# A change to a kernel

A Trainium2 kernel in raw Bass. Each change is traced through the code before it is run; then its result is given, and at the end why.

## The inputs

From the reference program:

~~~python
D_MODEL = 1024
BATCH = 1
SEQ = 256
DEPTH = 1
D_MIX = D_MODEL
HEAD_DIM = 64
G_WIDTH = D_MIX // 4
R_WIDTH = 3 * D_MIX // 8
M_WIDTH = D_MIX - G_WIDTH - R_WIDTH
G_HEADS = G_WIDTH // HEAD_DIM
R_HEADS = R_WIDTH // HEAD_DIM
M_HEADS = M_WIDTH // HEAD_DIM
CHUNK = 128
W_LORA = 64
A_LORA = 64
G_LORA = 128
CONV_K = 3
G_PROJ = 2 * G_WIDTH
R_PROJ = 3 * R_WIDTH + W_LORA + A_LORA + G_LORA
M_PROJ = 4 * M_WIDTH + 4 * M_HEADS
P_IN = G_PROJ + R_PROJ + M_PROJ
N_EXPERTS = 32
TOP_K = 4
D_FF = D_MODEL
SWIGLU_LIMIT = 7.0
SWIGLU_ALPHA = 1.702
MOE_BLOCK = 256
LN_EPS = 1e-5
RWKV_GN_EPS = 64e-5
DEEPNORM_ALPHA = (2 * DEPTH) ** 0.25
DEEPNORM_BETA = (8 * DEPTH) ** -0.25
kernel_name = 'hybrid_gmlp_rwkv7_mlstm_moe_encoder'
~~~

The reference program's inputs, by name, type and shape:

~~~text
x: float32 [1, 256, 1024]
w_in: float32 [1, 1024, 3480]
gmlp_ln_g: float32 [1, 256]
gmlp_ln_b: float32 [1, 256]
gmlp_ws: float32 [1, 4, 128, 128]
gmlp_bs: float32 [1, 4, 128]
rwkv_mu: float32 [1, 2, 1408]
rwkv_w0: float32 [1, 2, 384]
rwkv_w2: float32 [1, 2, 64, 384]
rwkv_a0: float32 [1, 2, 384]
rwkv_a2: float32 [1, 2, 64, 384]
rwkv_g2: float32 [1, 128, 384]
rwkv_k_k: float32 [1, 384]
rwkv_k_a: float32 [1, 384]
rwkv_r_k: float32 [1, 6, 64]
rwkv_ln_g: float32 [1, 384]
rwkv_ln_b: float32 [1, 384]
mlstm_conv_w: float32 [1, 3, 768]
mlstm_conv_b: float32 [1, 768]
mlstm_gate_b: float32 [1, 24]
mlstm_ln_g: float32 [1, 384]
w_out: float32 [1, 1024, 1024]
ln1_g: float32 [1, 1024]
ln1_b: float32 [1, 1024]
router_w: float32 [1, 1024, 32]
router_b: float32 [1, 32]
exp_w1: float32 [1, 32, 1024, 2048]
exp_b1: float32 [1, 32, 2048]
exp_w2: float32 [1, 32, 1024, 1024]
exp_b2: float32 [1, 32, 1024]
ln2_g: float32 [1, 1024]
ln2_b: float32 [1, 1024]
~~~

## The kernel

This version passes the check below. Parts that the changes do not touch are left out, as marked.

~~~python
import numpy as np
import concourse.bass as bass
from concourse import mybir
from contextlib import ExitStack
P = 128
D = 1024
S = 256
KD = D // P
NCH = S // P
HD = 64
RH = 6
RW = RH * HD
NP = RH // 2
# ... lines 14 to 23 left out
LEVELS = (1, 2, 4, 8, 16, 32, 64)
NL = len(LEVELS)
KAPPA = float(np.exp(-0.5))
ALPHA = 2.0 ** 0.25
LN_EPS = 1e-5
GN_EPS = 64e-5
BIG = 1e30
C_ID, C_TRI0, C_ONES, C_IOTA = 0, P, 2 * P, 3 * P
NKEEP = 4 * P
# ... lines 33 to 38 stand in the diff
NCONST = C_SELM + RH * P
def constants():
    c = np.zeros((P, NCONST), np.float32)
    i = np.arange(P)
    row, col = i[:, None], i[None, :]
    c[:, C_ID:C_ID + P] = row == col
    c[:, C_TRI0:C_TRI0 + P] = row < col
    c[:, C_BONE:C_BONE + P] = row // HD == col // HD
    for d in range(2):
        before = (row < col) if d == 0 else (row > col)
# ... lines 49 to 58 stand in the diff
    c[:, C_ONES:C_ONES + P] = 1.0
    c[:, C_IOTA:C_IOTA + P] = np.arange(P)[None, :] % SLOTS
    return c
ROWS = {}
# ... lines 63 to 68 left out
T_TILES = ([("C", 0, "v", 2), ("C", 128, "wa", 0), ("C", 256, "gd", 0)]
# ... lines 70 to 74 left out
NT = len(T_TILES)
# ... lines 76 to 79 left out
def encoder_kernel(nc, t, out, dbg=None):
# ... lines 81 to 86 left out
    with ctx:
        def sem(name):
            return ctx.enter_context(nc.semaphore(name))
# ... lines 90 to 93 left out
        bank = [ctx.enter_context(nc.psum_tensor(f"bank{i}", [P, 512], f32)) for i in range(8)]
# ... lines 95 to 101 left out
        def view(o, *shape):
            n = int(np.prod(shape))
            a = pool_t[:, o:o + n]
            names = "abcd"[:len(shape)]
            if len(shape) == 1:
                return a
            return a.rearrange(f"p ({' '.join(names)}) -> p {' '.join(names)}",
                               **{k: v for k, v in zip(names[1:], shape[1:])})
        def rview(slot, o, *shape):
            n = int(np.prod(shape))
            a = ring[:, slot * SLOT + o:slot * SLOT + o + n]
            names = "abcd"[:len(shape)]
            if len(shape) == 1:
                return a
            return a.rearrange(f"p ({' '.join(names)}) -> p {' '.join(names)}",
                               **{k: v for k, v in zip(names[1:], shape[1:])})
        def pview(b, o, *shape):
            n = int(np.prod(shape))
            a = bank[b][:, o:o + n]
            names = "abcd"[:len(shape)]
            if len(shape) == 1:
                return a
            return a.rearrange(f"p ({' '.join(names)}) -> p {' '.join(names)}",
                               **{k: v for k, v in zip(names[1:], shape[1:])})
# ... lines 126 to 129 left out
        o_xT = carve(2048)
        xT = view(o_xT, KD, S)
# ... lines 132 to 140 left out
        gam = view(carve(2 * NP), NP, 2)
# ... lines 142 to 150 left out
        o_si1 = carve((NP - 1) * 2 * 2 * S)
# ... lines 152 to 155 left out
        kk = view(o_kk, NP, S)
        g2 = view(carve(RW), RW)
        own = view(carve(11), 11)
        top[0] = o_even + SLOT + KD * NE + NE + 2 * KD - NP * S
        rT = view(carve(768), NP, S)
        bon = view(carve(768), NP, S)
        o_m = top[0]
        o_kT = carve(768)
        kT = view(o_kT, NP, S)
        o_vT = carve(768)
        vT = view(o_vT, NP, S)
# ... lines 167 to 171 left out
        wbuf = view(carve(512), 2, 4, HD)
# ... lines 173 to 189 left out
        kkraw = rview(4, 0, NP, S)
        kksq = rview(4, 768, NP, S)
# ... lines 192 to 194 left out
        row0 = view(o_grp, 2, S)
        row1 = view(o_kT, 2, S)
        row2 = view(o_grp + 512, 2, S)
# ... lines 198 to 207 stand in the diff
        def prep_buffers(o):
            return {name: rview(o, 512 * i, 2, S) for i, name in
                    enumerate(("srel", "exc", "inc", "inv", "kdir", "tmpk"))} | {
                        name: rview(o, 3072 + S * i, S) for i, name in enumerate(("rrk", "kka", "kds"))}
        prep_ = [prep_buffers(slot) for slot in (2, 3, 2)]
        ar_, kt_, bt_ = [], [], []
        for o in (2048, 0):
            ar_.append(rview(4, o, 2, NCH, 2, P))
            kt_.append(rview(4, o + 1024, 2, NCH, P))
            bt_.append(rview(4, o + 1536, 2, NCH, P))
        ar_.append(view(o_si, 2, NCH, 2, P))
        kt_.append(rview(3, 1536, 2, NCH, P))
        bt_.append(rview(3, 2560, 2, NCH, P))
        wout = [rview(h, 0, KD, 512) for h in range(2)]
        top[0] = o_even + SLOT
        assert o_cst == o_xT + SLOT
# ... lines 224 to 257 left out
        w1s = [rview(s, 0, 2, 2 * F) for s in (2, 3, 5, 4)]
        w2s = [rview(h, 0, 4, D) for h in range(2)]
        assert top[0] + SLOT <= POOLN
        w1x = [view(o, 2, 2 * F) for o in (POOLN - SLOT, o_even, o_xT, o_cst)]
        ident = kst[:, C_ID:C_ID + P]
# ... lines 263 to 265 left out
        def scan_const(o, n):
            return cst[:, o - NKEEP:o - NKEEP + n]
        bones = scan_const(C_BONE, P)
        hsel = scan_const(C_HSEL, 2)
        def mask_nq(d):
            return scan_const(C_MASK2 + 3 * P * d, 256)
        def mask_mp(d):
            return scan_const(C_MASK2 + 3 * P * d + P, 256)
        def tri(d, inclusive):
            return scan_const(C_MASK2 + 3 * P * d + P * inclusive, P)
        def gmask(n):
            return scan_const(C_GM + n * P, P)
        def part(a, n, late):
            return a.rearrange("p j (b two m) -> p two (j b) m", two=2, m=LEVELS[n])[:, late]
# ... lines 280 to 293 stand in the diff
            return pcol[:, ROWS[name] + i:ROWS[name] + i + 1]
        LNO = {"gg": (0, GW), "gb": (GW, GW), "rg": (2 * GW, RW), "rb": (2 * GW + RW, RW),
               "mg": (2 * GW + 2 * RW, RW)}
        def wide(a, n):
            return a.unsqueeze(1).broadcast_to([P, n] + list(a.shape[1:]))
# ... lines 299 to 317 left out
        s_proj = sem("proj_tile_done")
        s_base = sem("proj_tile_read_by_act")
# ... lines 320 to 331 left out
        s_ops = sem("scan_operands_ready")
        s_bon = sem("bonus_products_ready")
        s_prod = sem("products_done")
        s_prev = sem("products_evacuated")
        s_nqf = sem("key_products_done")
# ... lines 337 to 342 stand in the diff
        s_a = sem("level_product_done")
        s_g = sem("level_product_masked")
        s_xn = sem("level_update_done")
# ... lines 346 to 365 left out
        s_de = sem("decay_factors_done")
# ... lines 367 to 444 left out
        def _(sp):
            def load_piece(p):
                _, n, slot = PIECES[p]
                sp.dma_start(rview(slot, 0, KD * n), t["w_in_" + p]).then_inc(s_piece[p], 16)
# ... lines 449 to 451 left out
            sp.dma_start(rview(slot, 0, KD * P), t["w_in_C"][:, 0:KD * P]).then_inc(s_first, 16)
            sp.dma_start(xT[:, 4:8], x_T[:, 4:8]).then_inc(s_xT[1], 16)
            sp.dma_start(rview(slot, KD * P, KD * (n - P)), t["w_in_C"][:, KD * P:]).then_inc(s_piece["C"], 16)
# ... lines 455 to 461 left out
            sp.wait_ge(s_proj, NT)
            load_piece("G")
            sp.wait_ge(s_proj, NT + 2)
            load_piece("H")
            sp.wait_ge(s_proj, NT + 4)
            sp.dma_start(wout[0], w_out[:, :, 0:512]).then_inc(s_wout, 16)
            sp.wait_ge(s_proj, NT + 6)
# ... lines 469 to 508 left out
            sp.wait_ge(s_ops, NP)
            load_slot(0, 2, False)
            load_slot(1, 1, True)
            sp.wait_ge(s_o, NP - 1)
            load_slot(0, 3, False)
            sp.wait_ge(s_o, NP)
            load_slot(0, 0, False)
            sp.wait_ge(s_ot, NP)
# ... lines 517 to 540 left out
            for n in range(4):
# ... lines 542 to 545 left out
                c, cols = n // 2, slice(512 * (n % 2), 512 * (n % 2) + 512)
                sp.dma_start(out_d[:, c, cols], x_tok[:, c, cols]).then_inc(s_out, 16)
            sp.wait_ge(s_out, 16 * 4)
        @block.scalar
        def _(act):
# ... lines 551 to 558 left out
            def base_of(i):
                act.wait_ge(s_proj, i + 1)
                if i >= 2:
                    act.wait_ge(s_shift, i - 1)
                piece, col, kind, j = T_TILES[i]
                if i < NR:
# ... lines 565 to 568 left out
                    A(base[:, i % 2], bank[i % 4][:, 0:S], ACT.Copy, scale=own[:, m:m + 1]).then_inc(s_base, 1)
                else:
                    A(base[:, i % 2], bank[i % 4][:, 0:S], ACT.Identity, bias=par("cb", j),
                      scale=par("cw", 6 + j)).then_inc(s_base, 1)
# ... lines 573 to 602 left out
            A(vtok[:, 0], bank[4][:, 0:RW], ACT.Copy)
            A(vtok[:, 1], bank[5][:, 0:RW], ACT.Copy).then_inc(s_vev, 1)
# ... lines 605 to 607 left out
            A(gate_r[:, 0], bank[6][:, 0:RW], ACT.Copy)
            A(gate_r[:, 1], bank[7][:, 0:RW], ACT.Copy).then_inc(s_vev, 1)
# ... lines 610 to 617 left out
            def key_scales(pt):
# ... lines 619 to 621 left out
                A(b["rrk"], rT[:, pt], ACT.Copy, scale=par("rk", pt))
                A(b["kka"], kT[:, pt], ACT.Copy, scale=par("ka", pt)).then_inc(s_ksc, 1)
# ... lines 624 to 630 left out
            def token_values(j):
                act.wait_ge(s_proj, NT + j + 1)
                A(mv[:, j, :, 0:HD], bank[(NT + j) % 4][:, 0:RW].rearrange("p (h e) -> p h e", h=RH),
                  ACT.Copy).then_inc(s_base, 1)
            def out_gates(j):
                act.wait_ge(s_proj, NT + j + 1)
                b = bank[(NT + j) % 4]
                A(osig[:, j - 2], b[:, 0:RW], ACT.Sigmoid)
                A(gt[:, j - 2], b[:, RW:RW + 24], ACT.Copy).then_inc(s_base, 1)
# ... lines 640 to 645 stand in the diff
            decay_exps(0)
            token_values(0)
            decay_exps(1)
            token_values(1)
# ... lines 650 to 655 left out
            gelu(4)
            nc.scalar.preload_act_table_set("natural_log_exp_and_others")
            act.wait_ge(s_grow, 1)
# ... lines 659 to 664 stand in the diff
                act.wait_ge(s_mb, h + 1)
                if h:
                    act.wait_ge(s_pt, h)
                else:
                    act.wait_ge(s_gcol, 2)
                for d, col, sc, t0, n in ((0, 0, 0, 0, S), (0, S, 1, P, P), (1, 0, 0, 0, P), (1, P, 1, 0, S)):
                    last = A(ebuf[:, d, col:col + n], bank[3][:, S * d + t0:S * d + t0 + n], ACT.Relu,
                             bias=gcolm[:, d, sc, h:h + 1])
                last.then_inc(s_arg, 1)
            def factors(h):
                act.wait_ge(s_arg, h + 1)
# ... lines 676 to 701 stand in the diff
                            A(emt, emt, ACT.Exp, scale=-1.0).then_inc(s_gcev, 1)
                        args(2 * pt)
                    if n == 4:
# ... lines 705 to 711 left out
                for step in range(2):
                    for d in range(2):
                        c = d if step == 0 else 1 - d
                        act.wait_ge(s_w, 4 * pt + 2 * step + d + 1)
                        A(wbuf[:, d, c::2], pview(4 * d, 0, 2, HD), ACT.Copy).then_inc(s_wev, 1)
                    if step == 0:
                        factors(2 * pt + 1)
                    for d in range(2):
                        c = d if step == 0 else 1 - d
                        act.wait_ge(s_u, 4 * pt + 2 * step + d + 1)
                        A(ubuf[:, d, c::2], pview(4 * d + 2, 256, 4, HD)[:, c::2], ACT.Copy).then_inc(s_uev, 1)
                    if step == 0:
                        for d in range(2):
                            act.wait_ge(s_h, 2 * pt + d + 1)
                            for h in range(2):
                                hp = slice(HD * h, HD * h + HD)
                                last = A(hst[hp, d, hp], bank[4 * d][hp, 0:HD], ACT.Copy, scale=gam[hp, pt, d:d + 1])
                            last.then_inc(s_hev, 1)
                act.wait_ge(s_o, pt + 1)
                A(oT, pview(3, 0, NCH, P), ACT.Copy).then_inc(s_oTe, 1)
                if pt < NP - 1:
                    identities()
            for g in range(3):
                act.wait_ge(s_gT, g + 1)
                A(xT[:, 2 * g:2 * g + 2, :], pview(g, 0, 2, S), ACT.Copy).then_inc(s_gTe, 1)
# ... lines 737 to 739 left out
            A(xT[:, 6:8, :], pview(3, 0, 2, S), ACT.Copy).then_inc(s_gTe, 1)
# ... lines 741 to 747 left out
            def turned_back(n):
                act.wait_ge(s_x1t, n + 1)
                c, q = n // 2, n % 2
                A(xT[:, 4 * q:4 * q + 4, P * c:P * c + P], pview(n, 0, 4, P), ACT.Copy).then_inc(s_x1e, 1)
# ... lines 752 to 761 left out
            A(xsr, bank[7][:, :], ACT.Copy).then_inc(s_xsr, 1)
            act.wait_ge(s_gtr2, 1)
            A(xs, pview(7, 0, 4, P), ACT.Copy).then_inc(s_xs, 1)
            act.wait_ge(s_moe, 2)
            npass = act.value_load(npass_i[0:1, 0:1], min_val=1, max_val=MAXPASS)
            with act.Fori(0, npass) as p:
                with act.Fori(0, NE) as e:
# ... lines 769 to 772 left out
                    A(xsr, bank[7][:, :], ACT.Copy).then_inc(s_xsr, 1)
                    act.wait_ge(s_gts, it + 1)
                    A(gT, bank[6][:, 0:S], ACT.Copy).then_inc(s_gtev, 1)
                    act.wait_ge(s_htr, it + 1)
                    A(hT, pview(4, 0, 4, P), ACT.Copy).then_inc(s_htev, 1)
                    act.wait_ge(s_gtr2, it + 2)
                    A(xs, pview(7, 0, 4, P), ACT.Copy).then_inc(s_xs, 1)
                    act.wait_ge(s_w2, it * 2 + 2)
                    A(ysb, bank[6][:, :], ACT.Copy).then_inc(s_yev, 1)
            nc.scalar.preload_act_table_set("natural_log_exp_and_others")
            act.wait_ge(s_eps, 1)
            for c in range(NCH):
                act.wait_ge(s_var2, NCH + c + 1)
                v = mvar[:, c, 1:2]
                A(small[:, 22 + c:23 + c], mvar[:, c, 0:1], ACT.Copy, scale=-1.0).then_inc(s_ach, 1)
# ... lines 788 to 793 left out
            A(small[:, 23:24], small[:, 23:24], ACT.Copy, scale=mvar[:, 1, 1:2]).then_inc(s_ach, 1)
# ... lines 795 to 798 left out
        def _(pe):
            mm = nc.tensor.matmul
            tr = nc.tensor.transpose
# ... lines 802 to 806 left out
            def bank_free(i):
                if i >= 4:
                    if i - 4 < NT:
                        pe.wait_ge(s_shift, i - 3)
                    else:
                        pe.wait_ge(s_base, i - 3)
            def t_tile(i):
                p, col, _, _ = T_TILES[i]
# ... lines 815 to 825 left out
                last.then_inc(s_proj, 1)
            def tok_tile(j):
# ... lines 828 to 835 left out
                last.then_inc(s_proj, 1)
# ... lines 837 to 861 left out
            mm(bank[7][:, 0:S], bones, kf[:, 512:768], start=True, stop=True).then_inc(s_ss, 1)
# ... lines 863 to 865 left out
            for c in range(NCH):
                for pt in range(NP):
                    last = tr(bank[4 + c][:, P * pt:P * pt + P], vT[:, pt, P * c:P * c + P], ident)
# ... lines 869 to 873 left out
            for c in range(NCH):
                last = mm(bank[6 + c][:, 0:RW], gd[:, P * c:P * c + P], g2, start=True, stop=True)
# ... lines 876 to 878 left out
            pe.wait_ge(s_base, NT + 4)
            pe.wait_ge(s_vev, 1)
            for k in range(4):
                for c in range(NCH):
                    last = tr(bank[4 + k // 2][0:RH, S * (k % 2) + P * c:S * (k % 2) + P * c + P],
                              gt[:, c, RH * k:RH * k + RH], ident)
            last.then_inc(s_gtr, 1)
            tok_tile(5)
            def m_rows(h):
                if h:
                    pe.wait_ge(s_pt, h)
                for d in range(2):
                    last = mm(bank[3][:, S * d:S * d + S], scan_const(C_SELM + P * h, P)[0:RH],
                              row1[0:RH, d], start=True, stop=True)
                last.then_inc(s_mb, 1)
            def scores(h):
                pe.wait_ge(s_arg, h + 1)
                hp = slice(HD * (h % 2), HD * (h % 2) + HD)
                for sc in range(NCH):
                    last = mm(bank[3][:, S * sc:S * sc + S], qk[hp, 3 + h // 2, P * sc:P * sc + P], qk[hp, h // 2],
                              start=True, stop=True)
                last.then_inc(s_sc, 1)
            def weigh(h):
# ... lines 902 to 905 left out
                nd = pview(7, 0, 2, NCH, 65)
                for d, c, parts in ((0, 0, ((0, 0),)), (0, 1, ((0, P), (1, S))),
                                    (1, 0, ((0, 0), (1, P))), (1, 1, ((1, S),))):
                    for n, (sc, col) in enumerate(parts):
                        last = mm(nd[:, d, c], pbuf[:, d, col:col + P], mv[:, sc, h], start=(n == 0),
                                  stop=(n == len(parts) - 1))
                last.then_inc(s_pv, 1)
            def gate_cols():
                pe.wait_ge(s_grow, 2)
                for kind, r in ((0, row3), (1, row0)):
                    for d in range(2):
                        for c in range(NCH):
                            i = 12 * (2 * kind + d) + RH * c
                            tr(bank[7][:, i:i + RH], r[0:RH, d, P * c:P * c + P], ident[0:RH, 0:RH])
            def scans_turned(pt, b):
# ... lines 921 to 923 left out
                for c in range(NCH):
                    last = tr(bank[b][:, P * c:P * c + P], oT[:, c], ident)
                last.then_inc(s_ot, 1)
            def bonus_sums(pt):
                if pt:
                    pe.wait_ge(s_oev, pt)
                pe.wait_ge(s_bon, pt + 1)
# ... lines 931 to 937 stand in the diff
            pe.wait_ge(s_one, 1)
            pe.wait_ge(s_msk_c, 16)
            for pt in range(NP):
                ar, kt, bt = ar_[pt], kt_[pt], bt_[pt]
                pe.wait_ge(s_ops, pt + 1)
                for d in range(2):
                    for c in range(NCH):
                        for a in (1, 0):
                            for h in range(2):
                                hp = slice(HD * h, HD * h + HD)
# ... lines 948 to 950 left out
                                last = mm(bank[4 * d + h][:, o:o + P], lhs, rhs, start=True, stop=True)
                                if c == 1 and a == 0:
                                    last.then_inc(s_prod, 1)
                def key_products(d):
                    if d and pt:
# ... lines 956 to 961 stand in the diff
                            last = mm(pview(key_bank(pt, d, h), 0, 2, 256)[:, c], kt[hp, d, c],
                                      ar[hp, d, c].rearrange("p a t -> p (a t)"), start=True, stop=True)
                            if c == 1:
# ... lines 965 to 990 stand in the diff
                    weigh(2 * pt - 1)
                    neighbours(0)
                    key_products(1)
# ... lines 994 to 996 left out
                for n in range(1, NL):
                    for d in range(2):
                        if n == 1 and d == 1:
# ... lines 1000 to 1013 stand in the diff
                        for g in range(4):
                            last = mm(pview(3, P * g, NCH, HD), wsT[:, g], gel[:, :, GW + HD * g:GW + HD * g + HD],
                                      start=True, stop=True)
# ... lines 1017 to 1030 left out
                    if n == 2:
                        pe.wait_ge(s_nqe, 4 * pt + 4)
                        if pt == NP - 1:
# ... lines 1034 to 1037 left out
                for step in range(2):
                    for d in range(2):
                        c = d if step == 0 else 1 - d
                        if step == 1:
                            pe.wait_ge(s_hev, 2 * pt + d + 1)
                        w = bank[4 * d]
                        if step == 1:
                            mm(w[:, 0:P], ar[:, d, c, 0], hst[:, d], start=True, stop=False)
                        for h in range(2):
                            last = mm(w[:, HD * h:HD * h + HD], nqT[:, d, 2 * h + c, 0:P], v_of(c, h), start=(step == 0),
                                      stop=(step == 0 or h == 1))
                        last.then_inc(s_w, 1)
                    if step == 0:
                        weigh(2 * pt)
                    for d in range(2):
                        c = d if step == 0 else 1 - d
# ... lines 1054 to 1062 stand in the diff
                            pe.wait_ge(s_uev, 4 * pt + d + 1)
                            for h in range(2):
                                hp = slice(HD * h, HD * h + HD)
                                mm(bank[4 * d][hp, 0:HD], bktok[:, d, 0, hp], ubuf[:, d, 2 * h + d], start=True, stop=False)
                                last = mm(bank[4 * d][hp, 0:HD], bktok[:, d, 1, hp], v_of(d, h), start=False, stop=True)
# ... lines 1068 to 1071 left out
                for c in range(NCH):
                    for d in range(2):
                        for h in range(2):
                            j = 2 * h + c
                            mm(bank[3][HD * h:HD * h + HD, P * c:P * c + P], ubuf[:, d, j], mp[:, d, 0, j],
                               start=(d == 0), stop=False)
                        for h in range(2):
                            j = 2 * h + c
                            mm(bank[3][HD * h:HD * h + HD, P * c:P * c + P], v_of(c, h), nqT[:, d, j, P:2 * P],
                               start=False, stop=False)
                    last = mm(bank[3][:, P * c:P * c + P], hst[:, 1 - c], ar[:, 1 - c, c, 1], start=False, stop=True)
                last.then_inc(s_o, 1)
            def turn_group(g):
                pe.wait_ge(s_grp, 7 if g == 3 else 5)
                for n, k in enumerate(OUT_ORDER[g]):
                    for c in range(NCH):
                        last = tr(pview(g, 0, 2, S)[:, n, P * c:P * c + P], grp[:, c, P * k:P * k + P], ident)
                last.then_inc(s_gT, 1)
            def out_proj(c, hf, ks):
                for k in ks:
                    last = mm(bank[4 + 2 * c + hf][:, :], xT[:, k, P * c:P * c + P],
# ... lines 1093 to 1095 left out
            def turn_sum(n):
                c, q = n // 2, n % 2
                for k in range(4):
                    last = tr(pview(n, 0, 4, P)[:, k], x_tok[:, c, P * (4 * q + k):P * (4 * q + k + 1)], ident)
                last.then_inc(s_x1t, 1)
            def logits(c, q):
                pe.wait_ge(s_x1e, 2 * c + q + 1)
                for k in range(4 * q, 4 * q + 4):
                    last = mm(bank[4 + c][:, 0:NE], xT[:, k, P * c:P * c + P], rwg[:, 0, k], start=(k == 0),
# ... lines 1105 to 1107 left out
            def residual(c):
                pe.wait_ge(s_x1, c + 1)
                for hf in range(2):
                    mm(bank[2 * c + hf][:, :], al_id, x_tok[:, c, 512 * hf:512 * hf + 512], start=True, stop=False,
                       skip_group_check=True)
            pe.wait_ge(s_wout, 32)
            weigh(2 * NP - 1)
            scans_turned(NP - 1, 6)
# ... lines 1116 to 1122 left out
            mm(bank[2][:, 0:2 * NE], ones, rsum.rearrange("p a e -> p (a e)"), start=True, stop=True).then_inc(s_rwb, 1)
# ... lines 1124 to 1131 left out
            pe.wait_ge(s_oev, NP)
# ... lines 1133 to 1154 left out
            mm(total, ones, msk[:, 1], start=False, stop=True).then_inc(s_pos, 1)
# ... lines 1156 to 1167 left out
            def combine(c, stop, done=None):
                for hf in range(2):
                    hp = slice(SLOTS * hf, SLOTS * hf + SLOTS)
                    last = mm(bank[2 * c + hf][:, :], gT[hp, P * c:P * c + P], ysb[hp, :], start=False, stop=stop,
                              skip_group_check=True)
# ... lines 1173 to 1181 left out
            def expert(it, turn, odd, final):
# ... lines 1183 to 1204 left out
                for c in range(NCH):
                    last = tr(bank[6][:, P * c:P * c + P], gsel[:, c], ident)
                last.then_inc(s_gts, 1)
                pe.wait_ge(s_ht, it + 1)
                for j in range(4):
                    last = tr(pview(4, 0, 4, P)[:, j], hr[:, j:j + 509:4], ident)
# ... lines 1211 to 1217 left out
                for k in range(KD):
# ... lines 1219 to 1222 left out
                    for hf in range(2):
                        last = mm(bank[6][SLOTS * hf:SLOTS * hf + SLOTS, :],
# ... lines 1225 to 1249 left out
        def _(pool):
# ... lines 1251 to 1258 left out
            def mask_factors(h):
                pool.wait_ge(s_de, h + 1)
                for d in range(2):
                    diag = ebuf[:, d].rearrange("p (b t) -> p b t", b=3)[:, 0::2]
                    last = nc.gpsimd.tensor_tensor(diag, diag, tri(d, 1).unsqueeze(1).broadcast_to([P, 2, P]), ALU.mult)
                last.then_inc(s_dm, 1)
            def step(ins):
                psteps[0] += 1
# ... lines 1267 to 1287 stand in the diff
            pool.wait_ge(s_grp, 7)
            nc.gpsimd.memset(gT, 0.0).then_inc(s_zero, 1)
            nc.gpsimd.memset(ysb, 0.0).then_inc(s_yev, 1)
            pool.wait_ge(s_x1, NCH)
            pool.dma_start(lnr, ln_rows[:, 2:4]).then_inc(s_late2, 16)
# ... lines 1293 to 1295 left out
            step(nc.gpsimd.tensor_tensor(xe, xe, lnr[:, 0, 512:1024], ALU.mult))
            nc.gpsimd.tensor_tensor(xe, xe, lnr[:, 1, 512:1024], ALU.add).then_inc(s_finp, 1)
        @block.vector
        def _(dve):
# ... lines 1300 to 1328 left out
            def shifted(i):
                dve.wait_ge(s_base, i + 1)
# ... lines 1331 to 1345 left out
            for j in range(NP):
# ... lines 1347 to 1355 left out
            for i in range(13, NT):
# ... lines 1357 to 1388 left out
            def prep_operands(pt):
# ... lines 1390 to 1400 left out
                last.then_inc(s_ops, 1)
# ... lines 1402 to 1408 left out
            dve.wait_ge(s_ops, 1)
# ... lines 1410 to 1417 left out
            dve.wait_ge(s_ops, NP)
# ... lines 1419 to 1446 left out
            def gmlp_out():
                dve.wait_ge(s_gmix, 1)
                for g in range(4):
                    last = V.scalar_tensor_tensor(grp[:, :, HD * g:HD * g + HD], pview(3, P * g, NCH, HD), par("bs", g),
                                                  gel[:, :, HD * g:HD * g + HD], ALU.add, ALU.mult)
                group_done(last)
            def args(h):
# ... lines 1454 to 1456 left out
                for d, col, sc, t0, n in ((0, 0, 0, 0, S), (0, S, 1, P, P), (1, 0, 0, 0, P), (1, P, 1, 0, S)):
                    last = V.tensor_scalar(ebuf[:, d, col:col + n], bank[3][:, S * d + t0:S * d + t0 + n],
                                           gcolm[:, d, sc, h:h + 1], 0.0, ALU.add, ALU.max)
                last.then_inc(s_arg, 1)
            def weights(h):
# ... lines 1462 to 1465 left out
                for d, col, src, n in ((0, 0, 0, S), (0, S, S + P, P), (1, 0, 0, P), (1, P, S, S)):
                    last = V.tensor_tensor(pbuf[:, d, col:col + n], ebuf[:, d, col:col + n], bank[3][:, src:src + n], ALU.mult)
                last.then_inc(s_pt, 1)
            def divide(h):
# ... lines 1470 to 1472 left out
                nd = pview(7, 0, 2, NCH, 65)
# ... lines 1474 to 1485 left out
            def scans_out(pt, b):
                dve.wait_ge(s_ot, pt + 1)
                V.tensor_copy(orw, pview(b, 0, NCH, 2, HD)).then_inc(s_oev, 1)
# ... lines 1489 to 1505 left out
            for pt in range(NP):
                def masked(d, n):
                    dve.wait_ge(s_a, 12 * pt + 2 * n + d - 1)
                    V.tensor_tensor(gm[:, d], pview(4 * d, 0, 2, P), wide(gmask(n), 2), ALU.mult).then_inc(s_g, 1)
                def key_products(d, h):
                    dve.wait_ge(s_nqf, 4 * pt + 2 * d + h + 1)
                    V.tensor_tensor(nqT[:, d, 2 * h:2 * h + 2], pview(key_bank(pt, d, h), 0, 2, 256),
                                    wide(mask_nq(d), 2), ALU.mult).then_inc(s_nqe, 1)
                for d in range(2):
                    near = scan_const(C_X1 + P * d, P).bitcast(i32)
                    dve.wait_ge(s_yid, 2 * pt + d + 1)
# ... lines 1517 to 1523 stand in the diff
                        key_products(0, 1)
                        key_products(0, 0)
                    elif d == 0:
# ... lines 1527 to 1531 left out
                for n in range(1, NL):
                    for d in range(2):
                        masked(d, n)
                    if n == 1:
# ... lines 1536 to 1540 left out
                        if pt == NP - 1:
# ... lines 1542 to 1545 left out
                    if n == (3 if pt else 2):
                        dve.wait_ge(s_bs, pt + 1)
                        if pt == 0:
                            V.tensor_copy(emt, pview(7, 24, 2, NCH, RH)).then_inc(s_gcol, 1)
                            V.tensor_scalar(gcolm, pview(7, 0, 2, NCH, RH), -1.0, None, ALU.mult).then_inc(s_gcol, 1)
                            dve.wait_ge(s_gcol, 2)
                        V.tensor_copy(bsum[:, :, 2 * pt:2 * pt + 2], pview(7, 64, NCH, 2)).then_inc(s_bev, 1)
# ... lines 1553 to 1582 left out
            divide(2 * NP - 1)
            norm_mean("m", flat(hm), HD)
            norm_var("m", flat(hm), sq, HD, LN_EPS)
            scans_out(NP - 1, 6)
# ... lines 1587 to 1602 left out
            V.tensor_scalar(al_id, ident, ALPHA, None, ALU.mult).then_inc(s_al, 1)
# ... lines 1604 to 1720 left out
            def centred_half(n):
                c, cols = n // 2, slice(512 * (n % 2), 512 * (n % 2) + 512)
# ... lines 1723 to 1727 left out
            def scaled_half(n, centred_at):
                c, cols = n // 2, slice(512 * (n % 2), 512 * (n % 2) + 512)
# ... lines 1730 to 1740 left out
def kernel(**inputs):
# ... lines 1742 to 1764 left out
    cols = [given(n).reshape(-1, P).T for n in ("rwkv_mu", "rwkv_w0", "rwkv_a0", "rwkv_k_k", "rwkv_k_a", "rwkv_r_k",
# ... lines 1766 to 1785 left out
~~~

## The check

Each version is built for the chip and then run in the instruction-level simulator with its race detector on. The run must end, and the outputs must be finite and agree with the reference within bounds. A version can fail by a data race, a semaphore race, a deadlock, NaN or inf, wrong values, a read of memory that it has not written, or a refusal by the build. The simulator fills memory that was never written with NaN and refuses most reads of bytes that still belong to an earlier tile.

## Change 1, to the kernel above

~~~diff
--- before.py
+++ after.py
@@ -33,6 +33,7 @@
 C_BONE = NKEEP
 C_MASK2 = C_BONE + P
 C_GM = C_MASK2 + 2 * 3 * P
+C_FOLD = C_GM
 C_X1 = C_GM + NL * P
 C_HSEL = C_X1 + 2 * P
 C_SELM = C_HSEL + 2
@@ -49,10 +50,13 @@
         o = C_MASK2 + 3 * P * d
         c[:, o:o + P] = before
         c[:, o + P:o + 2 * P] = before | (row == col)
-        c[:, o + 2 * P:o + 3 * P] = before.T
+        c[:, o + 2 * P:o + 3 * P] = before.T & (row // HD == col // HD)
         c[:, C_X1 + d * P:C_X1 + d * P + P] = (row // 2 == col // 2) & (row % 2 == 1 - d) & (col % 2 == d)
+    c[:, C_FOLD:C_FOLD + HD] = row[:, 0:1] % HD == np.arange(HD)[None, :]
     for n, m in enumerate(LEVELS):
-        c[:, C_GM + n * P:C_GM + n * P + P] = (row // HD == col // HD) & (row % HD // m == col % HD // m)
+        if n:
+            w = HD if n == NL - 1 else HD // 2
+            c[:, C_GM + n * P:C_GM + n * P + P] = (row // w == col // w) & (row % w // m == col % w // m)
     c[:, C_HSEL:C_HSEL + 2] = row // HD == np.arange(2)[None, :]
     for h in range(RH):
         c[h, C_SELM + h * P:C_SELM + (h + 1) * P] = 1.0
@@ -198,10 +202,11 @@
         row3 = view(o_grp + 1024, 2, S)
         nqT = rview(2, 0, 2, 4, 256)
         mp = rview(2, 2048, 2, 2, 4, P)
-        m_early = [view(o_xT + 512 * b, 2, 2, P) for b in range(4)]
+        m_early = [view(o_xT + 512 * b, 2, 2, P) for b in range(3)]
+        m_last = view(o_xT + 1536, 2, 4 * HD)
         ym = rview(3, 0, 2, 4, P)
         oT = rview(3, 3584, NCH, P)
-        tT = rview(3, 1024, 2, 2, P)
+        tT = rview(3, 1024, 2, P)
         gm = rview(3, 2048, 2, 2, P)
         bktok = rview(3, 3072, 2, 2, P)
         gsq = rview(3, 3584, NCH, GW)
@@ -280,14 +285,22 @@
         def split(a, d, n):
             a = a.rearrange("p j (b two m) -> p two (j b) m", two=2, m=LEVELS[n])
             return a if d else a[:, ::-1]
-        def by_late(a, d, n):
-            return a.rearrange("p j s -> p (j s)").rearrange("p (two b m) -> p two b m", two=2, m=LEVELS[n])
-        def half_cols(a, n):
-            return a.rearrange("p a (b m) -> p (a b) m", m=LEVELS[n])
+        def by_late(a, n):
+            return a.rearrange("p (two b m) -> p two b m", two=2, m=LEVELS[n])
+        def rows_of(b):
+            return slice(HD * b, HD * b + HD)
+        def y_blocks(d):
+            return ym[:, d, 0:2].rearrange("p a (b s) -> p (a b s)", b=2)
+        def y_last(d):
+            return ym[:, d, 2:4].rearrange("p a (b s) -> p (a b) s", b=2)
         def y_late(d):
-            return ym[:, d, 0:2].rearrange("p a (b s) -> p (a b) s", b=2)
+            return y_blocks(d)[:, 0:P]
         def y_early(d):
-            return ym[:, d, 2:4]
+            return y_blocks(d)[:, P:2 * P]
+        def y_block(d, j):
+            return y_blocks(d)[:, HD * j:HD * j + HD]
+        def y_bank(d):
+            return pview(4 * d + 1, 0, 4, HD)
         def key_bank(pt, d, h):
             return 4 * d + 2 if h == 0 else 7 if d and pt == 0 else 3
         def par(name, i):
@@ -337,6 +350,8 @@
         s_nqe = sem("key_products_evacuated")
         s_yid = sem("identity_laid")
         s_xup = sem("inverse_evacuated")
+        s_yl = sem("later_blocks_copied")
+        s_ml = sem("operand_between_blocks_copied")
         s_me = sem("early_columns_of_operand_ready")
         s_tt = sem("early_columns_turned")
         s_tev = sem("early_columns_evacuated")
@@ -640,6 +655,9 @@
             def gelu(j):
                 act.wait_ge(s_proj, NT + j + 1)
                 A(gel[:, j - 4], bank[(NT + j) % 4][:, 0:512], ACT.Gelu).then_inc(s_base, 1)
+            def identities():
+                for d in range(2):
+                    A(ym[:, d], ident.unsqueeze(1).broadcast_to([P, 4, P]), ACT.Copy).then_inc(s_yid, 1)
             act.wait_ge(s_shift, NT)
             key_scales(0)
             key_scales(1)
@@ -659,6 +677,8 @@
             A(row1[0:6], row1[0:6], ACT.Exp, scale=-1.0).then_inc(s_ach, 1)
             act.wait_ge(s_ach, 2)
             A(row1[0:6], row1[0:6], ACT.Ln, bias=1.0).then_inc(s_gact, 1)
+            act.wait_ge(s_ops, NP - 1)
+            identities()
             gelu(5)
             nc.scalar.preload_act_table_set("natural_log_exp_and_others")
             def args(h):
@@ -676,26 +696,32 @@
                 A(ebuf, ebuf, ACT.Exp, scale=-1.0).then_inc(s_de, 1)
             def turned_in(pt, n, d):
                 act.wait_ge(s_xn, 2 * NL * pt + 2 * n + d + 1)
-                y = pview(1 + 4 * d, 0, 4, P)
-                if n < NL - 1:
-                    A(by_late(ym[:, d], d, n + 1), split(y, d, n + 1), ACT.Copy).then_inc(s_xup, 1)
+                if n < NL - 2:
+                    A(by_late(y_blocks(d), n + 1), split(y_bank(d), d, n + 1), ACT.Copy).then_inc(s_xup, 1)
+                elif n == NL - 2:
+                    A(y_blocks(d), bank[4 * d + 1][:, 0:4 * HD], ACT.Copy).then_inc(s_xup, 1)
                 else:
-                    A(ym[:, d], y, ACT.Copy).then_inc(s_xup, 1)
-            def identities():
-                for d in range(2):
-                    A(ym[:, d], ident.unsqueeze(1).broadcast_to([P, 4, P]), ACT.Copy).then_inc(s_yid, 1)
-            act.wait_ge(s_ops, NP - 1)
-            identities()
+                    first = rows_of(d)
+                    A(y_last(d)[first], pview(4 * d + 1, 4 * HD, 4, HD)[first], ACT.Copy).then_inc(s_xup, 1)
             for pt in range(NP):
                 for n in range(1, NL):
                     if n == 1:
                         for d in range(2):
+                            later, first = rows_of(1 - d), rows_of(d)
+                            for h in (1, 0):
+                                act.wait_ge(s_prev, 4 * pt + 2 * d + 2 - h)
+                                A(m_last[later, d].rearrange("p (j s) -> p j s", j=4)[:, 2 * h:2 * h + 2],
+                                  pview(4 * d + h, 0, 2, 2, P)[later, :, 1, first], ACT.Copy).then_inc(s_ml, 1)
                             turned_in(pt, 0, d)
                     for d in range(2):
                         act.wait_ge(s_tt, 12 * pt + 2 * n + d - 1)
-                        A(tT[:, d], pview(4 * d + 2, 0, 2, P), ACT.Copy).then_inc(s_tev, 1)
+                        A(tT[:, d], bank[4 * d + 2][:, 0:P], ACT.Copy).then_inc(s_tev, 1)
                         if n == 2:
                             A(bktok[:, d], pview(4 * d + 2, 256, 2, P), ACT.Copy).then_inc(s_bkev, 1)
+                    if n == NL - 1:
+                        for d in range(2):
+                            later = rows_of(1 - d)
+                            A(y_last(d)[later], y_bank(d)[later], ACT.Copy).then_inc(s_yl, 1)
                     if n == 3:
                         if pt == 0:
                             act.wait_ge(s_gcol, 1)
@@ -931,7 +957,7 @@
                 for c in range(NCH):
                     last = mm(bank[7][:, 64 + 2 * c:66 + 2 * c], bon[:, pt, P * c:P * c + P], hsel, start=True, stop=True)
                 last.then_inc(s_bs, 1)
-            pe.wait_ge(s_base, NT + 6)
+            pe.wait_ge(s_base, NT + 5)
             pe.wait_ge(s_vev, 2)
             pe.wait_ge(s_grow, 1)
             pe.wait_ge(s_qk, 1)
@@ -956,6 +982,8 @@
                         pe.wait_ge(s_nqe, 4 * pt + 1)
                     elif pt:
                         pe.wait_ge(s_oTe, pt)
+                    elif d == 0:
+                        pe.wait_ge(s_base, NT + 6)
                     for c in range(NCH):
                         for h in range(2):
                             hp = slice(HD * h, HD * h + HD)
@@ -965,26 +993,42 @@
                                 last.then_inc(s_nqf, 1)
                 def neighbours(d):
                     pe.wait_ge(s_prev, 4 * pt + 2 * d + 2)
+                    pe.wait_ge(s_ml, 4 * pt + 2 * d + 1)
                     for j in range(4):
-                        last = mm(pview(4 * d + 1, 0, 4, P)[:, j], ym[:, d, j], ident, is_transpose=True, start=(j == 0),
-                                  stop=False, skip_group_check=True)
+                        last = mm(y_bank(d)[:, j], ym[:, d, j], scan_const(C_FOLD, HD), start=(j == 0), stop=False,
+                                  skip_group_check=True)
                     last.then_inc(s_xn, 1)
-                def cross(n, d):
-                    pe.wait_ge(s_me, 12 * pt + 2 * n + d - 1)
+                def level(n, d):
+                    pe.wait_ge(s_me, 10 * pt + 2 * n + d - 1)
+                    if n == 1:
+                        pe.wait_ge(s_ml, 4 * pt + 2 * d + 2)
+                    tr(bank[4 * d + 2][:, 0:P], y_early(d), ident).then_inc(s_tt, 1)
+                    for b in range(2):
+                        last = mm(pview(4 * d, 0, 2, P)[:, b], m_early[(n - 1) % 3][:, d, b], y_late(d), start=True, stop=True)
+                    last.then_inc(s_a, 1)
+                def last_level(d):
+                    first, later = rows_of(d), rows_of(1 - d)
                     for jj in range(2):
-                        last = mm(pview(4 * d, 0, 2, P)[:, jj], m_early[(n - 1) % 4][:, d, jj],
-                                  y_late(d)[:, 2 * jj:2 * jj + 2], start=True, stop=True)
+                        last = tr(bank[4 * d + 2][:, HD * jj:HD * jj + HD], y_blocks(d)[first, P * jj:P * jj + P],
+                                  ident[first, first])
+                    last.then_inc(s_tt, 1)
+                    for jj in range(2):
+                        last = mm(pview(4 * d, 0, 2, P)[:, jj], m_last[later, d, P * jj:P * jj + P],
+                                  y_blocks(d)[later, P * jj:P * jj + P], start=True, stop=True)
                     last.then_inc(s_a, 1)
-                def turn_early(n, d):
-                    for jj in range(2):
-                        last = tr(pview(4 * d + 2, 0, 2, P)[:, jj], y_early(d)[:, jj], ident)
-                    last.then_inc(s_tt, 1)
                 def update(n, d):
                     pe.wait_ge(s_g, 12 * pt + 2 * n + d - 1)
                     pe.wait_ge(s_tev, 12 * pt + 2 * n + d - 1)
-                    for jj in range(2):
-                        last = mm(part(pview(4 * d + 1, 2 * P * jj, 2, P), n, 1 - d), tT[:, d, jj], gm[:, d, jj],
-                                  start=False, stop=(n == NL - 1), skip_group_check=True)
+                    if n < NL - 1:
+                        for b in range(2):
+                            bp = rows_of(b)
+                            last = mm(part(y_bank(d)[bp], n, 1 - d), tT[:, d, bp], gm[:, d, b], start=False, stop=False,
+                                      skip_group_check=True)
+                    else:
+                        for jj in range(2):
+                            o = 4 * HD + P * jj
+                            last = mm(bank[4 * d + 1][rows_of(d), o:o + P], tT[:, d, HD * jj:HD * jj + HD], gm[:, d, jj],
+                                      start=False, stop=True, skip_group_check=True)
                     last.then_inc(s_xn, 1)
                 key_products(0)
                 if pt:
@@ -1000,14 +1044,16 @@
                             neighbours(1)
                         if n == 1:
                             pe.wait_ge(s_nqe, 4 * pt + (2 if pt else 1) + d)
-                        if n == 2:
+                        if n == 1:
                             tr(pview(4 * d + 2, 0, 4, P)[:, 2], bt[:, d, d], ident)
                             tr(pview(4 * d + 2, 0, 4, P)[:, 3], kt[:, d, d], ident).then_inc(s_bk, 1)
                         if n == 3:
                             pe.wait_ge(s_bkev, 2 * pt + d + 1)
                         pe.wait_ge(s_xup, 2 * NL * pt + 2 * (n - 1) + d + 1)
-                        turn_early(n, d)
-                        cross(n, d)
+                        if n < NL - 1:
+                            level(n, d)
+                        else:
+                            last_level(d)
                     if n == 1 and pt == NP - 1:
                         pe.wait_ge(s_gv, 1)
                         pe.wait_ge(s_nqe, 4 * pt + 4)
@@ -1054,9 +1100,13 @@
                         pe.wait_ge(s_wev, 4 * pt + 2 * step + d + 1)
                         if step == 0:
                             pe.wait_ge(s_xup, 2 * NL * pt + 2 * (NL - 1) + d + 1)
+                            pe.wait_ge(s_yl, 2 * pt + d + 1)
+                        first, later = rows_of(d), rows_of(1 - d)
                         for h in range(2):
                             j = 2 * h + c
-                            last = mm(pview(4 * d + 2, 256, 4, HD)[:, j], ym[:, d, j], wbuf[:, d, j], start=True, stop=True)
+                            u = pview(4 * d + 2, 256, 4, HD)[:, j]
+                            mm(u[first], y_block(d, j)[first], wbuf[first, d, j], start=True, stop=True)
+                            last = mm(u[later], y_last(d)[:, j], wbuf[:, d, j], start=True, stop=True)
                         last.then_inc(s_u, 1)
                     if step == 0:
                         for d in range(2):
@@ -1267,21 +1317,25 @@
                 ins.then_inc(s_pch, 1)
                 pool.wait_ge(s_pch, psteps[0])
             def early_columns(pt, n):
-                if n > 4:
-                    pool.wait_ge(s_a, 12 * pt + 2 * (n - 4))
+                if n > 3:
+                    pool.wait_ge(s_a, 12 * pt + 2 * (n - 3))
                 elif n == 1 and pt:
                     pool.wait_ge(s_a, 12 * pt)
                 for d in range(2):
                     if n == 1:
                         pool.wait_ge(s_prev, 4 * pt + 2 * d + 2)
-                    nc.gpsimd.tensor_copy(half_cols(m_early[(n - 1) % 4][:, d], n), part(mp[:, d, 1], n, d)).then_inc(s_me, 1)
+                    m = m_early[(n - 1) % 3][:, d]
+                    for b in range(2):
+                        cols = mp[:, d, 1, :, rows_of(b)].rearrange("p j (b two m) -> p two j b m", two=2, m=LEVELS[n])[:, d]
+                        last = nc.gpsimd.tensor_copy(m[:, b].rearrange("p (j b m) -> p j b m", j=4, m=LEVELS[n]), cols)
+                    last.then_inc(s_me, 1)
             for pt in range(NP):
                 if pt == NP - 1:
                     pool.wait_ge(s_ops, NP)
                     pool.dma_start(rw, t["router_w"][0].rearrange("(k p) e -> p k e", p=P)).then_inc(s_rw, 16)
                     pool.dma_start(rb, row_bc(t["router_b"][0])).then_inc(s_rw, 16)
                     pool.dma_start(lncol, t["ln1_cols"].rearrange("p (a k) -> p a k", a=2)).then_inc(s_rw, 16)
-                for n in range(1, NL):
+                for n in range(1, NL - 1):
                     early_columns(pt, n)
                 mask_factors(2 * pt)
                 mask_factors(2 * pt + 1)
@@ -1517,7 +1571,7 @@
                     for h in range(2):
                         dve.wait_ge(s_prod, 4 * pt + 2 * d + h + 1)
                         V.copy_predicated(ym[:, d, 2 * h:2 * h + 2], wide(near, 2), pview(4 * d + h, 0, 2, 2, P)[:, :, 1])
-                    for h in range(2):
+                    for h in (1, 0):
                         V.tensor_tensor(mp[:, d, :, 2 * h:2 * h + 2].rearrange("p a c s -> p c a s"), pview(4 * d + h, 0, 2, 2, P),
                                         wide(mask_mp(d).rearrange("p (a s) -> p a s", a=2), 2), ALU.mult).then_inc(s_prev, 1)
                     if d == 0 and pt:
~~~

### Trace

1. The hunks, in order.
- `C_FOLD = C_GM`: the level-0 mask slot holds a [128,64] fold matrix; the third mask of `C_MASK2` becomes block diagonal; level masks use w = 32, or 64 at n = 6.
- `m_early` goes from 4 to 3 slots; `m_last` is at `o_xT + 1536`; `tT` shrinks to [2,128].
- New views `y_blocks`, `y_last`, `y_block`, `y_bank`, with `y_late` and `y_early` rewritten; semaphores `s_yl`, `s_ml`.
- ScalarE: `identities()` moves before `gelu(5)`; `turned_in` gets three forms; new copies into `m_last` (banks 4d+h) and `y_last[later]` (bank 4d+1).
- TensorE: `s_base` wait NT+6 becomes NT+5, with NT+6 in `key_products(0)`; `neighbours`, `level`, `last_level`, `update` rewritten; the `s_bk` transposes move from n = 2 to n = 1; the `u` matmul splits in two.
- GpSimd: `early_columns` for n = 1..5, two copies per d.
- VectorE: the `mp` loop runs h = 1, 0.

2. Space and shapes. `m_early` takes o_xT+0..1535, `m_last` 1536..2047, inside `carve(2048)`. `y_blocks(d)` is 256 columns, `y_last(d)` is [4,64]. In `update`, `part(y_bank(d)[bp], ...)` has 128 columns and `gm[:, d, b]` 128; `tT[:, d, bp]` gives 64 output partitions starting at 0 or 64. Operand pairs in `last_level` and `u[first]` start on the same partition. ScalarE reads PSUM and GpSimd touches SBUF only. Legal throughout.

3. Counts. `s_me`: five levels, two per level, 10 per pt. pt 0, n 1, d 0 waits 1; pt 1, n 1, d 0 waits 11; pt 2, n 5, d 1 waits 30 of 30. `s_a` and `s_tt` remain 12 per pt, since `last_level` increments each once. Slot reuse: pt 0, n 4 writes slot 0 after `s_a >= 2`, both level-1 products; n 5 waits 4; pt 1, n 1 waits 12. `s_yl` is 2 per pt, and `s_xup` stays 14 per pt. The counts agree.

4. Can the early `identities()` deadlock? ScalarE waits `s_ops >= 2` before `gelu(5)`. TensorE needs NT+6 only at `key_products(0)`; its products need `s_ops >= 1`. The body of `prep_operands` is left out. No printed wait makes `s_ops` depend on `gelu(5)`.

5. Do the products at pt 0 overwrite tile 5? The loop `range(13, NT)` is printed, but NT is not printed exactly. The products write banks 0, 1, 4, 5; `gelu(5)` reads bank `(NT+5) % 4`. The new NT+6 wait stands before the first writes of banks 2 and 3, so it closes the matter if tile 5 is in bank 2 or 3. The lines fixing NT are left out.

6. The new ScalarE reads of banks 4d+h against VectorE. pt 0, d 0: VectorE reads bank 0, bank 1 (`copy_predicated`), then bank 1 (`s_prev` = 1), then bank 0 (`s_prev` = 2). ScalarE h = 1 waits `2 - 1` = 1 and reads bank 1, after VectorE's last read of it. ScalarE h = 0 waits 2 and reads bank 0. pt 2, d 1: waits 11, then 12. While ScalarE is on bank 1, VectorE is on bank 0. The reversed `for h in (1, 0)` closes it.

7. TensorE overwrites against those reads. `neighbours(d)` writes bank 4d+1 after `s_ml >= 4pt+2d+1`, the h = 1 copy. `level(1, d)` writes bank 4d after `s_ml >= 4pt+2d+2`. `neighbours(1)` at pt 0 needs `s_ml` = 3; ScalarE reaches it after `turned_in(0, 0, 0)`, which needs only `neighbours(0)`, issued earlier. No cycle. `m_last` is rewritten at pt+1 after `s_prev`, which follows products issued after `last_level`.

8. The `s_bk` transposes at n = 1. They write bank 4d+2, columns 256..511, after the `s_nqe` wait that frees it from the h = 0 key product (pt 0: 1+d; pt 1, d 0: 6, h = 0 being second). ScalarE reads these columns into `bktok` at n = 2 with no `s_bk` wait printed; its `s_tt` wait 12pt+4+d-1 belongs to a later transpose, and the Trainium skill (TensorE: Matmul & The Clock Gate) states that matmuls end in program order. The n = 2 transpose follows `update(1, d)`, which waited `s_tev`. Closed by `s_tt`.

9. The `y_last[later]` copy at n = 6 reads bank 4d+1, partitions `later`, with no wait of its own. `update(6, d)` writes the same bank on `rows_of(d)`, columns 256..511. Partitions 0..63 and 64..127 are different quadrants, which the Trainium skill (PSUM — Partial Sum Buffer) says may be used at once. The data are final: `s_tt` at n = 6 follows `update(5, d)`. Its destination `ym[later, d, 2:4]` was last read by `neighbours`. The reader waits `s_yl`. No conflict.

10. Accumulation bits. `neighbours` uses `start=(j == 0)` on 128 partitions, clearing bank 4d+1; j = 1..3 overwrite columns 64..255. Columns 256..511 keep clear bits, so `update(6, d)` with `start=False` overwrites the stale product there. That region is the off-diagonal block, which starts at zero, so overwrite is the needed behaviour.

11. Row tiles. The same PSUM page warns against different row tiles in one bank and quadrant. `u[first]` (64 rows) and `u[later]` write different quadrants of bank 4d+2. In `last_level`, the transposes use rows `first` into bank 4d+2, the products rows `later` into bank 4d. Nothing accumulates in `u`, so repeated `start=True` is harmless.

12. Values, levels 1..5. The fold turns each `ym[:, d, j]` into its two diagonal 64-blocks stacked by partition, because `near` entries lie within pairs. `y_late` has 128 columns as (j, block), 32 per j, hence w = 32. For block b, `m_early[:, d, b]` holds early columns of block b; the block-diagonal third mask zeroes its rows outside block b, so contraction over 128 partitions stays inside block b. The mask keeps equal j and equal sub-block. `update` uses `tT[:, d, bp]`, the early columns on rows of block b. Consistent with the old product T·G.

13. Last level, d = 0, first = 0..63. `turned_in` at n = 5 copies unsplit. `tr` of `y_blocks[first, 128 jj..]` gives partitions (j, col), 64 columns. `m_last[later, (j, s)]` is the raw product at rows `later`, columns `first`; there `before.T` (row > col) is all ones, so no mask is needed; for d = 1 the mirror holds. The product is masked by `row // 64 == col // 64`. The update lands on rows `first`, columns (j, later). `y_last[:, j]` thus holds columns `later` of Y: off-diagonal block on `first`, diagonal on `later`. `u[later] = y_last^T w` and `u[first] = y_block[first]^T w[first]` reproduce Y^T w, the block (later, first) being zero.

14. `identities()` for pt+1 follows `s_o`, later in TensorE order than the `u` matmuls reading `ym`. At pt 0 `s_ops >= 2` frees slot 3 as before the move.

15. Weighing. No printed line gives a certain fault. Open points are the bank of tile 5 (step 5) and the body of `prep_operands` (step 4). The riskiest new access is ScalarE's read of banks 4d+h, closed by `act.wait_ge(s_prev, 4 * pt + 2 * d + 2 - h)` and the two `s_ml` waits. The version is expected to pass.

Verdict before the run: it passes the check (chance of passing: 77 in 100).

### Result

The version passed the check.

## Why change 1 passed

A near version failed with a data race:

~~~text
RaceCondition: Serialization hazard (Pool instruction with Q7 core 0 reading SBUF partitions 64-79 then Pool instruction with Q7 core 4 reading SBUF partitions 64-79): the earlier instruction is Pool instruction #33 and engine Pool is only synchronized with Pool instructions through #28 when the current instruction issues; two Q7 cores both reading, or both writing, the same 16 SBUF partitions at the same time can corrupt data and hang the Pool engine (seen on trn2 hardware). Make the Pool engine wait for the earlier instruction's completion before it issues the current one.
Earlier instruction:
[cut]
~~~

From that version to this one (the hunks that bear on the fault; 5 others are left out):

~~~diff
--- before.py
+++ after.py
@@ -51,5 +51,5 @@
         c[:, o:o + P] = before
         c[:, o + P:o + 2 * P] = before | (row == col)
-        c[:, o + 2 * P:o + 3 * P] = before.T
+        c[:, o + 2 * P:o + 3 * P] = before.T & (row // HD == col // HD)
         c[:, C_X1 + d * P:C_X1 + d * P + P] = (row // 2 == col // 2) & (row % 2 == 1 - d) & (col % 2 == d)
     c[:, C_FOLD:C_FOLD + HD] = row[:, 0:1] % HD == np.arange(HD)[None, :]
@@ -707,4 +708,9 @@
                     if n == 1:
                         for d in range(2):
+                            later, first = rows_of(1 - d), rows_of(d)
+                            for h in (1, 0):
+                                act.wait_ge(s_prev, 4 * pt + 2 * d + 2 - h)
+                                A(m_last[later, d].rearrange("p (j s) -> p j s", j=4)[:, 2 * h:2 * h + 2],
+                                  pview(4 * d + h, 0, 2, 2, P)[later, :, 1, first], ACT.Copy).then_inc(s_ml, 1)
                             turned_in(pt, 0, d)
                     for d in range(2):
@@ -984,4 +994,5 @@
                 def neighbours(d):
                     pe.wait_ge(s_prev, 4 * pt + 2 * d + 2)
+                    pe.wait_ge(s_ml, 4 * pt + 2 * d + 1)
                     for j in range(4):
                         last = mm(y_bank(d)[:, j], ym[:, d, j], scan_const(C_FOLD, HD), start=(j == 0), stop=False,
@@ -989,5 +1000,7 @@
                     last.then_inc(s_xn, 1)
                 def level(n, d):
-                    pe.wait_ge(s_me, 12 * pt + 2 * n + d - 1)
+                    pe.wait_ge(s_me, 10 * pt + 2 * n + d - 1)
+                    if n == 1:
+                        pe.wait_ge(s_ml, 4 * pt + 2 * d + 2)
                     tr(bank[4 * d + 2][:, 0:P], y_early(d), ident).then_inc(s_tt, 1)
                     for b in range(2):
@@ -1314,21 +1326,8 @@
                         pool.wait_ge(s_prev, 4 * pt + 2 * d + 2)
                     m = m_early[(n - 1) % 3][:, d]
-                    if n < NL - 1:
-                        for b in range(2):
-                            bp = rows_of(b)
-                            lay = dict(j=4, m=LEVELS[n])
-                            cols = mp[bp, d, 1, :, bp].rearrange("p j (b two m) -> p two j b m", two=2, m=LEVELS[n])[:, d]
-                            last = nc.gpsimd.tensor_copy(m[bp, b].rearrange("p (j b m) -> p j b m", **lay), cols)
-                    else:
-                        later = rows_of(1 - d)
-                        last = nc.gpsimd.tensor_copy(m_last[later, d].rearrange("p (j s) -> p j s", j=4), mp[later, d, 1, :, rows_of(d)])
+                    for b in range(2):
+                        cols = mp[:, d, 1, :, rows_of(b)].rearrange("p j (b two m) -> p two j b m", two=2, m=LEVELS[n])[:, d]
+                        last = nc.gpsimd.tensor_copy(m[:, b].rearrange("p (j b m) -> p j b m", j=4, m=LEVELS[n]), cols)
                     last.then_inc(s_me, 1)
-            pool.wait_ge(s_proj, NT + 6)
-            step(nc.gpsimd.memset(view(o_xT, 1536), 0.0))
-            def later_blocks(pt):
-                for d in range(2):
-                    later = rows_of(1 - d)
-                    pool.wait_ge(s_xup, 2 * NL * pt + 2 * (NL - 2) + d + 1)
-                    nc.gpsimd.tensor_copy(y_last(d)[later], y_blocks(d)[later].rearrange("p (j s) -> p j s", j=4)).then_inc(s_yl, 1)
             for pt in range(NP):
                 if pt == NP - 1:
@@ -1574,5 +1572,5 @@
                         dve.wait_ge(s_prod, 4 * pt + 2 * d + h + 1)
                         V.copy_predicated(ym[:, d, 2 * h:2 * h + 2], wide(near, 2), pview(4 * d + h, 0, 2, 2, P)[:, :, 1])
-                    for h in range(2):
+                    for h in (1, 0):
                         V.tensor_tensor(mp[:, d, :, 2 * h:2 * h + 2].rearrange("p a c s -> p c a s"), pview(4 * d + h, 0, 2, 2, P),
                                         wide(mask_mp(d).rearrange("p (a s) -> p a s", a=2), 2), ALU.mult).then_inc(s_prev, 1)
~~~

The riskiest place is `early_columns` on GpSimd, where two `tensor_copy` instructions per `d` follow each other with no wait.

The near version cut them by partition: `mp[bp, d, 1, :, bp]` into `m[bp, b]`, starting at partition 0 or 64. Q7 cores in a Pool compute instruction are counted from the operand's start partition, so core 0 took partitions 64-79 for a start of 64, while core 4 takes them in a 128-partition instruction. The message states the rule: two cores both reading, or both writing, the same 16 partitions at once can corrupt data and hang Pool. The cores it names fix the kind of pair: a read that starts at partition 64, then a read that starts at partition 0 and reaches partitions 64-79. The printed part names no source lines, so it does not say which of the removed half-partition copies came first; `mask_factors` is a printed candidate for the later instruction. The Trainium skill (GPSIMD Engine Reference) says consecutive Pool instructions do not synchronise the cores.

This version reads `mp[:, d, 1, :, rows_of(b)]` and writes `m[:, b]`: all 128 partitions from 0, each core on its own 16, as in the original kernel's single copy. The mask term `& (row // HD == col // HD)` zeroes the rows outside block `b`, keeping the product right. The half-partition copy into `m_last` moved to ScalarE, ordered by `act.wait_ge(s_prev, 4 * pt + 2 * d + 2 - h)` and the `s_ml` waits. The half-partition copy of `later_blocks` into `y_last(d)[later]` also left GpSimd; ScalarE now makes it and increments `s_yl`. A chip run: not run.

The trace in hindsight. Steps 6, 7 and 12 carried the forecast: the `s_prev` and `s_ml` waits, and the block-diagonal mask. The counts recompute: `s_me` 1, 11, 30; `s_prev` 11, 12 at pt 2, d 1; `s_ml` 3 for `neighbours(1)` at pt 0.

The trace never checked which Q7 cores the two unwaited GpSimd copies use; step 2 looked only at their memory, so the risk shown by the near version went unexamined.

Steps 4 and 5 rested on left-out lines (`prep_operands`, NT); step 14 assumed what slot 3 held, partly unprinted. The pass settles these in the simulator: no deadlock from the earlier `identities()`, no race on tile 5's bank.

To carry over. When a change slices GpSimd compute operands by partition, compare the start partitions of Pool instructions that touch the same SBUF partitions: a start of 64 beside a start of 0 puts two Q7 cores on the same 16 partitions unless a completion wait stands between them.
